# A change to a kernel

A Trainium2 kernel in raw Bass. Each change is traced through the code before it is run; then its result is given, and at the end why.

## The inputs

From the reference program:

~~~python
D_MODEL = 1024
BATCH = 1
SEQ = 512
DEPTH = 1
D_MIX = D_MODEL
N_GROUPS = 4
GROUP = D_MIX // N_GROUPS
HEAD_DIM = 64
LRU_BLOCKS = GROUP // HEAD_DIM
LRU_BLOCK_DIM = GROUP // LRU_BLOCKS
LRU_CONV = 4
LRU_C = 8.0
SC_CONV = 3
FOX_HEADS = GROUP // HEAD_DIM
NSA_HEADS = GROUP // HEAD_DIM
CMP_LEN = 32
CMP_STRIDE = 16
CMP_HIDDEN = 128
SLC_BLOCK = 64
SLC_TOPK = 16
WINDOW = 512
Q_BLOCK = 128
REL_BUCKETS = 32
REL_MAX_DIST = 128
D_FF = ((8 * D_MODEL // 3 + 255) // 256) * 256
NEG_INF = -1e30
BIG = 1e30
RMS_EPS = 1e-6
C_LRU_X = 0
C_LRU_G = C_LRU_X + GROUP
C_SC_B = C_LRU_G + GROUP
C_SC_C = C_SC_B + GROUP
C_SC_X = C_SC_C + GROUP
C_FOX_Q = C_SC_X + GROUP
C_FOX_K = C_FOX_Q + GROUP
C_FOX_V = C_FOX_K + GROUP
C_FOX_F = C_FOX_V + GROUP
C_NSA_Q = C_FOX_F + FOX_HEADS
C_NSA_KV = C_NSA_Q + GROUP
C_NSA_G = C_NSA_KV + 6 * HEAD_DIM
N_IN = C_NSA_G + 3 * NSA_HEADS
DEPTH_2 = 4
N_MIXERS = 3
GRID_W = 64
EPS = 1e-6
CONV_WIDTH = 31
NAT_HEADS = 16
NAT_MAX_KH = 8
NAT_KW = 16
def setup_inputs(seed=0):
    out = dict(first_inputs(seed))
    for name, value in second_inputs(seed + 1).items():
        if name != "x":
            out[name + "_2"] = value
    return out
def setup_inputs(seed=0):
    import zlib
    import numpy as np
    out = dict(_drawn_inputs(seed))
    spreads = {}
    factors = {'lru_b_gates': 8.0,
     'fox_f_bias': 27.944,
     'fox_qk_norm': 4.907,
     'nsa_qk_norm': 5.835,
     'nsa_gate_bias': 8.0,
     'norm_ffn': 3.622,
     'norm1_g_2': 2.846,
     'conv_b_in_2': 3.824,
     'conv_ln_g_2': 3.867,
     'conv_ln_b_2': 3.996,
     'nat_q_norm_g_2': 8.0,
     'nat_k_norm_g_2': 8.0,
     'nat_rpb_2': 50.414,
     'ret_gn_g_2': 26.617,
     'norm2_g_2': 5.169,
     'conv_dw_b_2': 3.264,
     'ffn_dw_b_2': 5.319}
    for name, (base, spread) in spreads.items():
        noise = np.random.default_rng([zlib.crc32(name.encode()), seed]).standard_normal(out[name].shape)
        drawn = base * np.exp(spread * noise) if base else spread * noise
        out[name] = __import__('jax').numpy.asarray(drawn.astype(out[name].dtype))
    for name, factor in factors.items():
        out[name] = (out[name] * factor).astype(out[name].dtype)
    return out
~~~

## The kernel

This version passes the check below. Parts that the changes do not touch are left out, as marked.

~~~python
import itertools
import math
from collections import deque
from contextlib import ExitStack
import numpy as np
import concourse.bass as bass
from concourse import mybir
T = 512
D = 1024
DC = 8
FFC = 22
EPS = 1e-6
NEG = -1.0e30
ML = 896
# ... lines 15 to 19 left out
NKEY = 256
# ... lines 21 to 24 left out
TAPS_PE = (2, 3, 3, 4, 4, 4, 6, 16)
# ... lines 26 to 35 left out
    out, at = {}, 0
# ... lines 37 to 70 left out
    def __init__(self, aps, free=()):
        self.spare = deque((ap, free) for ap in aps)
    def get(self):
        return Slot(self, *self.spare.popleft())
class Slot:
    def __init__(self, ring, ap, free):
        self.ring, self.ap, self.free = ring, ap, free
    def done(self, *events):
        self.ring.spare.append((self.ap, events))
# ... lines 80 to 82 left out
    def wait_ge(self, sem, value):
        if self.passed.get(id(sem), 0) < value:
            self.passed[id(sem)] = value
            self.e.wait_ge(sem, value)
class Count:
    def wait_ge(self, *a):
        return self
    def then_inc(self, *a):
        return self
# ... lines 92 to 96 left out
def build(nc, wst, xin, prm, cst, gatew, cmpw1, cmpw2, relm, natb, rope, dist, out):
# ... lines 98 to 101 left out
    MUL, ADD, SUB, MAX, MIN = ALU.mult, ALU.add, ALU.subtract, ALU.max, ALU.min
    AX = mybir.AxisListType.X
    with ExitStack() as ctx:
# ... lines 105 to 117 left out
        BI = sb("BI", [128, 4, ML])
# ... lines 119 to 122 left out
        SM = sb("SM", [128, 160])
# ... lines 124 to 129 left out
        PSB = [ctx.enter_context(nc.psum_tensor(f"PS{i}", [128, T], f32)) for i in range(8)]
# ... lines 131 to 136 left out
        dve_made, act_made, pool_made, pe_made = sem("dve_made"), sem("act_made"), sem("pool_made"), sem("pe_made")
        out_stored = sem("out_stored")
        counted, value = {}, {}
        def did(s, *events, by=1):
            n = counted.get(id(s), 0) + by
            counted[id(s)] = n
            for event in events:
                value[event] = (s, n)
            return s, by
        def at(event):
            return value.get(event, (None, 0)) if counted["dry"] else value[event]
        def pcol(name, i=0):
            return PRM[:, POFF[name] + i:POFF[name] + i + 1]
        def cc(name, n):
            return CST[:, COFF[name]:COFF[name] + n]
        ident, ones, bones = cc("ident", 128), cc("ones", 128), cc("bones", 128)
        mask = cc("mask", ML)
        eps = SM[:, 159:160]
# ... lines 155 to 163 left out
        def half(ap, p):
# ... lines 165 to 171 left out
        def walk(steps):
            ids = itertools.count()
            def step(name, *args):
                i = next(ids)
                if name in steps:
                    steps[name](i, *args)
                return i
            tiles = Ring([TT[:, i, :] for i in range(NTILE)])
            pads = Ring([PD[:, i, :] for i in range(NPAD)])
            banks = Ring([p[:, :] for p in PSB])
            state = {"tile": 0, "loaded": 0, "split": 0, "small": 0, "beat": 0}
            pt_free = [(), ()]
# ... lines 184 to 224 left out
            def later(fn, delay=3, first=False):
                due = state["tile"] + delay
                if not first:
                    bg.append((due, fn))
                    return
                n = len(soon)
                while n and soon[n - 1][0] > due:
                    n -= 1
                soon.insert(n, (due, fn))
# ... lines 234 to 243 left out
            def mac(bank, mv, k, kc):
                b, j, closes = take_tile()
                h, l, made = mv[k]
                ends = k == kc - 1
# ... lines 248 to 285 left out
            def by_tokens(mv, evac):
                group = [banks.get() for _ in range(4)]
                for k, (h, l, made) in enumerate(mv):
                    four = [take_tile() for _ in range(4)]
                    b, j = four[0][0:2]
                    ends = k == len(mv) - 1
# ... lines 292 to 318 left out
                n["rs"] = tiles.get()
# ... lines 320 to 442 left out
            def out_norm(g, bufs, made):
                acc, s = tiles.get(), tiles.get()
# ... lines 445 to 454 left out
            def lru_in(c, bank, made):
                pad, xc = pads.get(), tiles.get()
# ... lines 457 to 510 left out
            def sc_x(c, bank, made):
                pad = pads.get()
# ... lines 513 to 560 left out
            def fox(j, bank, made):
# ... lines 562 to 586 left out
                attend([dict(q=q.ap, k=[k.ap, k.ap], made=(qt, kt), u=u, W=128 * (u + 1), extra=(extra, cum_made),
                             bias=[causal(mask, u)] * 2, bias_made=("cst2",), gate=lambda: None, gate_made=lambda: (),
# ... lines 589 to 591 left out
            def nsa_kv(j, bank, made):
                b = tiles.get()
                z = scaled(b.ap, bank, n_mix, made, b.free)
                if j == 0:
# ... lines 596 to 622 left out
                    def go():
                        hid, h_made = st["hid"]
                        b0, ht, b1, b2 = banks.get(), tiles.get(), banks.get(), banks.get()
                        sq, r = tiles.get(), tiles.get()
# ... lines 627 to 658 left out
            def nsa_q(c, bank, made):
# ... lines 660 to 678 left out
                def cmp_turn():
# ... lines 680 to 689 left out
                def cmp_values():
# ... lines 691 to 734 left out
            def ffn(norm, nxt, layer, final=False):
                hid = {}
                cur = {}
# ... lines 738 to 749 left out
                def conv(m, bank, made, off):
                    ch = (off + m // 2) + (22 if m % 2 == 0 else 0)
                    pad = pads.get()
# ... lines 753 to 784 left out
            step("gain", G8[:, 2:3], pcol("nat_q"), 0.125, "g8c", ("prm2",))
            n_ffn = new_norm("norm_ffn")
            linear(mixed, 8, residual(n_ffn, x_back=True), wide=True, late=6)
            norm = new_norm("norm1")
            ffn(n_ffn, norm, None)
# ... lines 790 to 795 stand in the diff
                diag = Ring([PT[:, i, j, :] for i in range(2) for j in range(4)], (*pt_free[0], *pt_free[1]))
                flat = BI[:, :, :].rearrange("p a b -> p (a b)")
                stage = Ring([flat[:, T * i:T * i + T] for i in range(7)], bias_free)
                def tap(c, j):
                    return pcol("conv_dw_w", 248 * ci + 31 * c + j)
                def pool_taps(ch, a, b):
                    j0 = TAPS_PE[ch["c"]]
                    for n in range(a, b):
# ... lines 804 to 810 stand in the diff
                        s.done((i, "add"))
                        if n == 1:
                            ch["first"].done((i, "add"))
                        ch["po_made"] = (i, "add")
                def dve_taps(ch, a, b):
# ... lines 816 to 822 stand in the diff
                    dve_taps(ch, n // 2, n)
# ... lines 824 to 845 stand in the diff
                    dgs = [dg[j // 4].ap[:, 128 * (j % 4):128 * (j % 4) + 128] for j in range(n)]
                    i = step("diagonals", dgs, [tap(c, j) for j in range(n)], [x for s in dg for x in s.free])
                    return dg, dgs, (i, "dg")
                def evac(m, bank, made):
                    c = m // 2
                    n_pe = TAPS_PE[c]
                    if m % 2 == 0:
                        g = tiles.get()
                        z = scaled(g.ap, bank, norm, made, g.free)
                        i = step("sigmoid", g.ap, g.ap, pcol("conv_b_in", 16 * ci + 8 + c), (z,))
                        cur["g"] = (g, (i, "sig"))
                        if c:
                            pool_taps(cur["ch"], TAPS_POOL[c - 1] // 2, TAPS_POOL[c - 1])
                        return
                    pad = pads.get()
                    step("clear", pad.ap[:, 0:15], pad.free)
                    step("clear", pad.ap[:, 527:542], ())
# ... lines 863 to 868 left out
                    before = cur.get("ch")
                    ch = cur["ch"] = dict(c=c, pad=pad, u=(i, "u"), own=banks.get(), acc=banks.get(), po=stage.get(),
                                          pe=("pe_taps", ci, c))
                    ch["two"] = ch["acc"] if c < 7 else banks.get()
                    pool_taps(ch, 0, TAPS_POOL[c] // 2)
                    dg, dgs, dg_made = cur["dg"]
                    if c < 7:
                        cur["dg"] = diagonals(c + 1)
                    def pe_taps():
                        step("pe_taps", dgs, dg_made, pad.ap, ch["u"], ch["acc"].ap, ch["acc"].free, ch["pe"])
                        for s in dg:
                            s.done(ch["pe"])
                    later(pe_taps, 5, first=True)
                    if before:
                        finish(before)
                    dve_taps(ch, 0, (31 - n_pe - TAPS_POOL[c]) // 2)
                cur["dg"] = diagonals(0)
                linear(norm["mv"], 16, evac, mid=lambda: norm_stats(norm), pace=1)
# ... lines 887 to 913 stand in the diff
                    o.done((i, "silu"))
# ... lines 915 to 920 stand in the diff
            def nat_layer(norm, nxt, bias_free):
                mv = [None] * 8
                cur = {}
                slot_free = [bias_free] * 4
                turned = Ring([PT[:, i, j, :] for i in range(2) for j in range(4)], (*pt_free[0], *pt_free[1]))
                def evac(m, bank, made):
# ... lines 927 to 936 left out
                    if kind < 2:
                        cur[kind] = (b, head_norm(b, z, G8[:, 2:3] if kind == 0 else pcol("nat_k")))
# ... lines 939 to 954 left out
                    def scores(n):
# ... lines 956 to 959 left out
                        bias = [[BI[:, (2 * c + p) % 4, NKEY * x:NKEY * x + NKEY] for p in range(2)]
# ... lines 961 to 1023 left out
            def ret_layer(norm, nxt, bias_free):
# ... lines 1025 to 1040 left out
                def head(h):
                    qk, vts, gs, cur = {}, [], [], {}
                    pt = h % 2
                    def decay():
# ... lines 1045 to 1136 left out
                for h in range(4):
                    p_made = head(h)["p"]
# ... lines 1139 to 1154 left out
        def tensor(e):
# ... lines 1156 to 1288 left out
            def cmp_norm(i, sq, made, bk, bk_free, r, r_free):
# ... lines 1290 to 1292 left out
                e.matmul(bk[:, 0:31], bones, sq[:, 0:31], start=True, stop=True).then_inc(*did(pe_made, (i, "mm")))
            def cmp_scores(i, c, q, made, sc, sc_free, b0, b0_free, b1, b1_free, mx):
                for event in (*made, *b0_free, *b1_free):
                    w.wait_ge(*at(event))
                for p, bk in enumerate((b0, b1)):
# ... lines 1298 to 1300 left out
                    t.then_inc(*did(pe_made, (i, "m", p)))
            def cmp_turn(i, sc, made, bks, pcs):
                pr = by31(sc[:, 0:256], 8)
                for p, (bk, bk_free) in enumerate(bks):
# ... lines 1305 to 1309 left out
                    t.then_inc(*did(pe_made, (i, "tr") if p else (i, "tr", 0)))
            def cmp_values(i, o, pc, after):
                for event in after:
                    w.wait_ge(*at(event))
                e.matmul(o, VC[0:31, 0:64], pc[0:31, 0:T], start=False, stop=True).then_inc(*did(pe_made, (i, "mm")))
            def pe_taps(i, dgs, dg_made, pad, u_made, bk, bk_free, event):
                for x in bk_free:
                    w.wait_ge(*at(x))
                w.wait_ge(*at(dg_made))
                w.wait_ge(*at(u_made))
# ... lines 1320 to 1331 stand in the diff
                e.matmul(bank, qk[2][:, 128 * j:128 * j + 128], qk[0], start=True, stop=False)
                e.matmul(bank, qk[3][:, 128 * j:128 * j + 128], qk[1], start=False, stop=True).then_inc(
                    *did(pe_made, (i, "mm")))
            def rs_tokens(i, rs, rs_made, rt, bank, bank_free):
                for event in bank_free:
# ... lines 1337 to 1339 left out
            def ret_values(i, u, v, made, pt, bank, bank_free, s6, mv, rs):
                for event in (*bank_free, *made):
# ... lines 1342 to 1344 left out
                t.then_inc(*did(pe_made, (i, "mm")))
            def ret_out(i, c, os, made, bank, bank_free, g, g_made, gain):
                for event in bank_free:
                    w.wait_ge(*at(event))
                w.wait_ge(*at(made))
                for u in range(4):
                    t = e.transpose(bank[:, 128 * u:128 * u + 128], os[u][:, 128 * c:128 * c + 128], ident)
                t.then_inc(*did(pe_made, (i, "tr")))
            walk(dict(
# ... lines 1354 to 1360 stand in the diff
            table = [None]
            LNEXP = "natural_log_exp_and_others"
            def ln_exp():
                if table[0] != LNEXP:
                    e.preload_act_table_set(LNEXP)
                    table[0] = LNEXP
            def split_block(i, b):
# ... lines 1368 to 1370 left out
                e.activation(WH[:, b % NSPLIT, :], RAW[:, b % NRAW, :], ACT.Copy).then_inc(*did(hi_made, ("hi", b)))
            def split_to(i, k, src, made):
                w.wait_ge(*at(made))
                e.activation(HH[:, k, :], src, ACT.Copy).then_inc(*did(act_made, (i, "hi")))
            def norm_chunk(i, k, gain, x_made, first, s, s_free, sq, total):
# ... lines 1376 to 1378 left out
                if first:
                    e.activation(XH[:, k, :], x, ACT.Copy, scale=gain).then_inc(*did(act_made, (i, "hi")))
                for event in s_free:
                    w.wait_ge(*at(event))
                e.activation(s, x, ACT.Square).then_inc(*did(act_made, (i, "sq")))
            def rsqrt(i, rs, rs_free, acc, made, mat, n, bank, bank_free):
# ... lines 1385 to 1387 left out
                w.wait_ge(*at("eps"))
# ... lines 1389 to 1392 left out
            def square(i, s, src, after):
                for event in after:
                    w.wait_ge(*at(event))
                e.activation(s, src, ACT.Square).then_inc(*did(act_made, (i, "sq")))
# ... lines 1397 to 1451 left out
            def taps(i, o, free, bank, src, made, name, c, nch, n, bias):
                w.wait_ge(*at(made))
                e.activation(bank, src[:, n - 1:n - 1 + T], ACT.Identity, scale=pcol(name, (n - 1) * nch + c),
                             bias=bias).then_inc(*did(act_made, (i, n - 1)))
            def ffn_taps(i, bank, pad, made, layer, ch):
                w.wait_ge(*at(made))
                e.activation(bank, pad[:, 1:513], ACT.Identity, scale=pcol("ffn_dw_w", 132 * layer + 44 + ch),
                             bias=pcol("ffn_dw_b", 44 * layer + ch)).then_inc(*did(act_made, (i, "c")))
# ... lines 1460 to 1508 left out
            def cmp_kv(i, hid, made, b0, b0_free, ht, ht_free, b1, b1_free, b2, b2_free, sq, sq_free):
# ... lines 1510 to 1512 left out
                e.activation(sq[:, 0:31], KC[:, 0:31], ACT.Square).then_inc(*did(act_made, (i, "sq")))
            def cmp_norm(i, sq, made, bk, bk_free, r, r_free):
# ... lines 1515 to 1517 left out
                w.wait_ge(*at((i, "mm")))
                e.activation(r[:, 0:31], bk[:, 0:31], ACT.Ln, scale=1.0 / 64, bias=eps).then_inc(
                    *did(act_made, (i, "ln")))
                w.wait_ge(*at((i, "ln")))
                e.activation(r[:, 0:31], r[:, 0:31], ACT.Exp, scale=-0.5).then_inc(*did(act_made, (i, "rs")))
            def cmp_scores(i, c, q, made, sc, sc_free, b0, b0_free, b1, b1_free, mx):
# ... lines 1524 to 1526 left out
                e.activation(pr, pr, ACT.Exp).then_inc(*did(act_made, (i, "exp")))
            def cmp_turn(i, sc, made, bks, pcs):
                for p in range(2):
# ... lines 1530 to 1532 left out
                    e.activation(pcs[p][0][0:31, 0:T], bks[p][0][0:31, :], ACT.Copy).then_inc(
                        *did(act_made, (i, "pc", p)))
            def diagonals(i, dgs, taps, free):
                for event in free:
                    w.wait_ge(*at(event))
# ... lines 1538 to 1555 stand in the diff
                    w.wait_ge(*at(event))
                w.wait_ge(*at(made))
                e.activation(y, o, ACT.Silu, scale=gain, bias=bias).then_inc(*did(act_made, (i, "silu")))
                w.wait_ge(*at((i, "silu")))
                e.activation(HH[:, k, :], y, ACT.Copy).then_inc(*did(act_made, (i, "hi")))
            def ret_gains(i, e_, u, l, w_, lg, nl):
                ln_exp()
                e.activation(e_, dec, ACT.Exp, scale=-math.log(2.0)).then_inc(*did(act_made, (i, "e")))
                w.wait_ge(*at((i, "u")))
                e.activation(l, u, ACT.Ln).then_inc(*did(act_made, (i, "l")))
            def decay(i, nl, lg, lg_made, free):
                ln_exp()
                w.wait_ge(*at((i, "min")))
                e.activation(dm, dm, ACT.Exp).then_inc(*did(act_made, (i, "dm")))
            def to_values(i, v, bank, rt, after):
                for event in after:
                    w.wait_ge(*at(event))
                e.activation(v, bank, ACT.Copy, scale=rt).then_inc(*did(act_made, (i, "v")))
            def ret_values(i, u, v, made, pt, bank, bank_free, s6, mv, rs):
                ln_exp()
                w.wait_ge(*at((i, "stats")))
                e.activation(rs, mv[:, 1:2], ACT.Ln, scale=1.0, bias=eps).then_inc(*did(act_made, (i, "ln")))
                w.wait_ge(*at((i, "ln")))
                e.activation(rs, rs, ACT.Exp, scale=-0.5).then_inc(*did(act_made, (i, "rs")))
            walk(dict(
                split_block=split_block, split_to=split_to, norm_chunk=norm_chunk, rsqrt=rsqrt, square=square,
                two_squares=two_squares, to_tokens=to_tokens, pair_scores=pair_scores, pair_turn=pair_turn, nat_scores=nat_scores, nat_turn=nat_turn, sigmoid=sigmoid, gelu=gelu,
# ... lines 1583 to 1589 stand in the diff
            def set_eps(i):
                e.memset(eps, EPS).then_inc(*did(dve_made, "eps"))
            def gain(i, o, src, factor, event, after):
                for x in ("prm", *after):
                    w.wait_ge(*at(x))
                e.tensor_scalar(o, src, factor, None, MUL).then_inc(*did(dve_made, event))
# ... lines 1596 to 1599 left out
            def norm_chunk(i, k, gain, x_made, first, s, s_free, sq, total):
                x = X[:, k, :]
                if not first:
                    for event in x_made:
                        w.wait_ge(*at(event))
                    e.tensor_scalar(XH[:, k, :], x, gain, None, MUL).then_inc(*did(dve_made, (i, "hi")))
                w.wait_ge(*at((i, "hi")))
                e.scalar_tensor_tensor(XL[:, k, :], x, gain, XH[:, k, :].bitcast(f32), MUL, SUB).then_inc(
                    *did(dve_made, (i, "lo")))
                if k and not (first and k % 2):
                    w.wait_ge(*at((i, "sq")))
                    w.wait_ge(*at(total))
                    e.tensor_tensor(sq, sq, s, ADD).then_inc(*did(dve_made, (i, "sum")))
            def add_x(i, m, bank, made):
                for event in made:
                    w.wait_ge(*at(event))
                e.tensor_tensor(X[:, m, :], bank, X[:, m, :], ADD).then_inc(*did(dve_made, (i, "x")))
# ... lines 1617 to 1673 left out
            def taps(i, o, free, bank, src, made, name, c, nch, n, bias):
# ... lines 1675 to 1769 left out
            def cmp_block(i, l0, b, made, blk, free):
# ... lines 1771 to 1776 left out
                for br in range(2):
                    r = slice(64 * br, 64 * br + 64)
                    o = blk[r].rearrange("p (l n) -> p l n", n=64)[:, :, 32 * br:32 * br + 31]
                    src = b[r, 16 * (l0 // 16):16 * (l0 // 16) + 496]
                    src = src.rearrange("p (n l) -> p l n", l=16)[:, l0 % 16:l0 % 16 + 8, :]
# ... lines 1782 to 1797 left out
            def cmp_scores(i, c, q, made, sc, sc_free, b0, b0_free, b1, b1_free, mx):
# ... lines 1799 to 1813 left out
                e.tensor_tensor(pr, pr, mx.unsqueeze(2).to_broadcast([128, 8, 31]), SUB).then_inc(
                    *did(dve_made, (i, "sub")))
            def cmp_soft(i, c, sc, sm, rc, made, gt):
# ... lines 1817 to 1825 left out
                ins.then_inc(*did(dve_made, (i, "gated")))
                w.wait_ge(*at((i, "gated")))
                e.tensor_tensor(pr, pr, rc.unsqueeze(2).to_broadcast([128, 8, 31]), MUL).then_inc(
                    *did(dve_made, (i, "p")))
            def ffn_taps(i, bank, pad, made, layer, ch):
                wn = 132 * layer
                w.wait_ge(*at((i, "c")))
                e.scalar_tensor_tensor(bank, pad[:, 0:512], pcol("ffn_dw_w", wn + ch), bank, MUL, ADD).then_inc(
                    *did(dve_made, (i, "l")))
                w.wait_ge(*at((i, "l")))
                e.scalar_tensor_tensor(bank, pad[:, 2:514], pcol("ffn_dw_w", wn + 88 + ch), bank, MUL, ADD).then_inc(
                    *did(dve_made, (i, "taps")))
            def gated(i, u, bank, bias, g, z, g_made):
# ... lines 1839 to 1852 stand in the diff
                            w.wait_ge(*at(event))
                        e.tensor_scalar(two, pad[:, 1:1 + T], taps[1], None, MUL).then_inc(
                            *did(dve_made, ("tap", ci, c, 1)))
                        continue
                    bank = two if n % 2 else own
                    w.wait_ge(*at(pe_event if n == 1 else ("tap", ci, c, n - 2)))
                    e.scalar_tensor_tensor(bank, pad[:, n:n + T], taps[n], bank, MUL, ADD).then_inc(
                        *did(dve_made, ("tap", ci, c, n)))
            def join(i, o, o_free, two, own, po, po_made, ends):
# ... lines 1862 to 1880 stand in the diff
                e.tensor_tensor(HL[:, k, :], y, HH[:, k, :].bitcast(f32), SUB).then_inc(*did(dve_made, (i, "lo")))
            def ret_gains(i, e_, u, l, w_, lg, nl):
                w.wait_ge(*at((i, "e")))
                e.tensor_scalar(u, e_, -1.0, 1.0, MUL, ADD).then_inc(*did(dve_made, (i, "u")))
                w.wait_ge(*at((i, "u")))
                e.tensor_scalar(w_, u, 1.0, 1e-30, SUB, ADD).then_inc(*did(dve_made, (i, "w")))
# ... lines 1887 to 1889 left out
                e.tensor_scalar(l, l, 1e-30, None, ADD).then_inc(*did(dve_made, (i, "l0")))
# ... lines 1891 to 1901 left out
            def decay(i, nl, lg, lg_made, free):
# ... lines 1903 to 1925 left out
            def rotate_2(i, bank, x2, a, x1, c, free, made, i0):
# ... lines 1927 to 1932 left out
                e.tensor_tensor(x1, x1, a, SUB).then_inc(*did(dve_made, (i, "x1")))
                w.wait_ge(*at((i, "x2c")))
                e.tensor_tensor(x2, x2, c, ADD).then_inc(*did(dve_made, (i, "x2")))
            def ret_scores(i, j, qk, qk_made, bank, bank_free, pt, after):
                for event in after:
                    w.wait_ge(*at(event))
                w.wait_ge(*at((i, "mm")))
                e.scalar_tensor_tensor(PT[:, pt, j, :], bank, 0.0625, dm[:, 384 - 128 * j:896 - 128 * j], MUL,
                                       MUL).then_inc(*did(dve_made, (i, "p")))
            def ret_values(i, u, v, made, pt, bank, bank_free, s6, mv, rs):
                w.wait_ge(*at((i, "mm")))
# ... lines 1944 to 1946 left out
            def ret_centre(i, o, bank, mean, rs, after):
                for event in after:
                    w.wait_ge(*at(event))
                e.tensor_scalar(o, bank, mean, rs, SUB, MUL).then_inc(*did(dve_made, (i, "o")))
            def ret_out(i, c, os, made, bank, bank_free, g, g_made, gain):
                w.wait_ge(*at(g_made))
                w.wait_ge(*at((i, "tr")))
                e.scalar_tensor_tensor(g, bank, gain, g, MUL, MUL).then_inc(*did(dve_made, (i, "m")))
            walk(dict(
                set_eps=set_eps, gain=gain, clear=clear, norm_chunk=norm_chunk, add_x=add_x, scaled=scaled,
                head_gain=head_gain, pair_scores=pair_scores, pair_normalise=pair_normalise, nat_scores=nat_scores, nat_normalise=nat_normalise,
                two_squares=two_squares, taps=taps,
# ... lines 1959 to 1965 stand in the diff
        def gpsimd(e):
            w = Waits(e)
            def split_block(i, b):
                w.wait_ge(*at(("hi", b)))
                e.tensor_tensor(WL[:, b % NSPLIT, :], RAW[:, b % NRAW, :], WH[:, b % NSPLIT, :].bitcast(f32),
                                SUB).then_inc(*did(lo_made, ("lo", b)))
            def split_to(i, k, src, made):
                w.wait_ge(*at((i, "hi")))
                e.tensor_tensor(HL[:, k, :], src, HH[:, k, :].bitcast(f32), SUB).then_inc(*did(pool_made, (i, "lo")))
            def norm_chunk(i, k, gain, x_made, first, s, s_free, sq, total):
                if first and k % 2:
# ... lines 1977 to 1983 stand in the diff
                        w.wait_ge(*at(po_made))
                    e.tensor_tensor(po, first, s, ADD).then_inc(*did(pool_made, (i, "add")))
            walk(dict(split_block=split_block, split_to=split_to, norm_chunk=norm_chunk, pool_tap=pool_tap))
        def sync(e):
            w = Waits(e)
            def fetch(i, dst, src, s, event, after):
                for x in after:
                    w.wait_ge(*at(x))
                e.dma_start(dst, src).then_inc(*did(s, event, by=16))
# ... lines 1993 to 2005 left out
        def _(e):
            sync(e)
        @block.vector
        def _(e):
            vector(e)
        @block.scalar
        def _(e):
            scalar(e)
        @block.gpsimd
        def _(e):
            gpsimd(e)
        @block.tensor
        def _(e):
# ... lines 2019 to 2039 left out
def kernel(**inp):
# ... lines 2041 to 2095 left out
    at = 0
# ... lines 2097 to 2155 left out
    tables = []
    for u in (0, 1, 3):
        qc, kc = 16 * u + col[:, None], NAT_KEYS[u] // 8 + kcol[None, :]
        first = np.clip(qc - 8, 0, 48)
# ... lines 2160 to 2174 left out
~~~

## The check

Each version is built for the chip and then run in the instruction-level simulator with its race detector on. The run must end, and the outputs must be finite and agree with the reference within bounds. A version can fail by a data race, a semaphore race, a deadlock, NaN or inf, wrong values, a read of memory that it has not written, or a refusal by the build. The simulator fills memory that was never written with NaN and refuses most reads of bytes that still belong to an earlier tile. The race detector takes semaphore waits and drains, with what follows from them, as order. Queue order serves between TensorE's matmuls and transposes, except in the row-tile case below; on another engine it does not order a compute instruction's write after an earlier compute instruction's read, whatever the distance. It also counts as data races, when nothing orders them, two engines on one PSUM bank and 32-partition quadrant, reads included; two matmuls from different row tiles of one tiling mode into one bank and quadrant; and two Pool instructions in which different Q7 cores both read or both write the same 16 partitions, the cores being counted from each operand's start partition. A wait on an engine's compute instruction covers its earlier compute instructions. Most reads of SBUF or PSUM bytes last written under another tensor's name are refused, padding included.

## Change 1, to the kernel above

~~~diff
--- before.py
+++ after.py
@@ -790,6 +790,10 @@
             bias_free = (st["max"],)
             pt_free[0] = tuple(x for _, free in st["rows"].spare for x in free)
             pt_free[1] = ()
+            def keep_warm(n):
+                bank = banks.get()
+                i = step("warm", bank.ap, bank.free, n)
+                bank.done((i, "mm"))
             def conv_layer(norm, nxt, ci, bias_free):
                 cur = {}
                 outs = []
@@ -804,7 +808,8 @@
                         s = stage.get()
                         before = ch["first"].ap if n == 1 else ch["po"].ap
                         i = step("pool_tap", s.ap, (ch["u"], *s.free, *ch["po"].free), ch["pad"].ap[:, j0 + n:j0 + n + T],
-                                 tap(ch["c"], j0 + n), ch["po"].ap, None if n == 0 else before, ch.get("po_made"))
+                                 tap(ch["c"], j0 + n), pcol("conv_dw_b", 8 * ci + ch["c"]) if n == 0 else None,
+                                 ch["po"].ap, None if n == 0 else before, ch.get("po_made"))
                         if n == 0:
                             ch["first"] = s
                             continue
@@ -816,7 +821,8 @@
                     c = ch["c"]
                     j0 = TAPS_PE[c] + TAPS_POOL[c]
                     step("dve_taps", ci, c, a, b, ch["own"].ap, ch["own"].free, ch["two"].ap, ch["two"].free, ch["pe"],
-                         ch["pad"].ap[:, j0:542], [tap(c, j) for j in range(j0, 31)], pcol("conv_dw_b", 8 * ci + c), ch["u"])
+                         ch["pad"].ap[:, j0:542], [tap(c, j) for j in range(j0, 31)], cur["p"].ap if c > 1 else None, cur["p_made"] if c > 1 else None,
+                         ch["u"])
                 def finish(ch):
                     c = ch["c"]
                     n = 31 - TAPS_PE[c] - TAPS_POOL[c]
@@ -824,22 +830,48 @@
                     ends = (("tap", ci, c, n - 2), ("tap", ci, c, n - 1))
                     ch["pad"].done(ch["pe"], ch["po_made"], *ends)
                     o = tiles.get()
-                    i = step("join", o.ap, o.free, ch["two"].ap, ch["own"].ap, ch["po"].ap, ch["po_made"], ends)
-                    ch["po"].done((i, "half"))
-                    ch["two"].done((i, "half"))
-                    ch["own"].done((i, "o"))
-                    if c == 7:
-                        i = step("join_pe", o.ap, ch["acc"].ap, (i, "o"), ch["pe"])
-                        ch["acc"].done((i, "o"))
+                    if c < 7:
+                        i = step("join", o.ap, o.free, ch["two"].ap, ch["own"].ap, ch["po"].ap, ch["po_made"], ends)
+                    else:
+                        i = step("join_last", o.ap, o.free, ch["two"].ap, ch["own"].ap, ch["acc"].ap, ch["po"].ap,
+                                 ch["po_made"], ch["pe"], ends)
+                        ch["acc"].done((i, "acc"))
+                    ch["po"].done((i, "po"))
+                    ch["two"].done((i, "two"))
+                    ch["own"].done((i, "own"))
                     outs.append((o, (i, "o")))
-                    def mean(k=len(outs) - 1):
-                        if k == 0:
-                            cur["d"] = banks.get()
-                        cur["mean"] = (step("add_up", k, cur["d"].ap, cur["d"].free, outs[k][0].ap, outs[k][1]), "mm")
-                    if c < 7:
-                        later(mean, 16)
-                    else:
-                        mean()
+                    if c == 0:
+                        later(pivot, 0, first=True)
+                        return
+                    if c == 1:
+                        for k in range(2):
+                            o, made = outs[k]
+                            outs[k] = (o, (step("less_pivot", o.ap, cur["p"].ap, made, cur["p_made"]), "o"))
+                            later(lambda k=k: square(k), 11, first=True)
+                            later(lambda k=k: add_up(k), 15)
+                        cur["d"], cur["var"] = banks.get(), banks.get()
+                    elif c < 7:
+                        later(lambda: square(c), 11, first=True)
+                        later(lambda: add_up(c), 15)
+                def pivot():
+                    bank = banks.get()
+                    cur["p"] = tiles.get()
+                    i = step("pivot", cur["p"].ap, cur["p"].free, outs[0][0].ap, outs[0][1], bank.ap, bank.free)
+                    bank.done((i, "p"))
+                    cur["p_made"] = (i, "p")
+                def square(k):
+                    s = tiles.get()
+                    o, made = outs[k]
+                    cur["sq", k] = (s, (step("square", s.ap, o.ap, (made, *s.free)), "sq"))
+                def add_up(k):
+                    o, made = outs[k]
+                    if k:
+                        i = step("add_up", k == 1, k == 7, cur["d"].ap, cur["d"].free, o.ap, made)
+                        cur["mean"] = (i, "mm")
+                    s, made = cur["sq", k]
+                    i = step("add_up", k == 0, k == 7, cur["var"].ap, cur["var"].free, s.ap, made)
+                    s.done((i, "mm"))
+                    cur["squares"] = (i, "mm")
                 def diagonals(c):
                     n = TAPS_PE[c]
                     dg = [diag.get() for _ in range((n + 3) // 4)]
@@ -887,27 +919,37 @@
                 norm_end(norm)
                 pool_taps(cur["ch"], TAPS_POOL[7] // 2, TAPS_POOL[7])
                 flush()
+                step("tables")
+                keep_warm(2)
                 finish(cur["ch"])
-                step("tables")
-                var = banks.get()
-                for k, (o, made) in enumerate(outs):
-                    i = step("center", o.ap, cur["d"].ap, (made, cur["mean"]))
-                    s = tiles.get()
-                    j = step("square", s.ap, o.ap, ((i, "o"), *s.free))
-                    j = step("add_up", k, var.ap, var.free, s.ap, (j, "sq"))
-                    s.done((j, "mm"))
-                cur["d"].done((i, "o"))
-                pt_free[0] = pt_free[1] = ((j, "mm"),)
-                rs = step("ln_rsqrt", var.ap, (j, "mm"))
+                square(7)
+                add_up(7)
+                d, var, t = cur["d"], cur["var"], tiles.get()
+                keep_warm(4)
+                cur["p"].done(("tap", ci, 7, 0))
+                pt_free[0] = pt_free[1] = (cur["squares"],)
+                rs = step("mean_square", d.ap, cur["mean"], t.ap, t.free)
+                t.done((rs, "v"))
                 ys = Ring([])
                 for _ in range(2):
                     y = banks.get()
                     ys.spare.append((y.ap, y.free))
+                def center(k):
+                    o, made = outs[k]
+                    outs[k] = (o, (step("center", o.ap, d.ap, (made, cur["mean"])), "o"))
+                def scale(k):
+                    return step("ln_scale", outs[k][0].ap, var.ap, (outs[k][1], (rs, "rs")))
+                center(0)
+                step("ln_rsqrt", var.ap, t.ap, rs, cur["squares"])
+                for k in range(1, 3):
+                    center(k)
                 mv = []
-                scales = [step("ln_scale", outs[0][0].ap, var.ap, (rs, "rs"))]
+                scales = [scale(0)]
                 for k, (o, _) in enumerate(outs):
                     if k < 7:
-                        scales.append(step("ln_scale", outs[k + 1][0].ap, var.ap, (rs, "rs")))
+                        scales.append(scale(k + 1))
+                    if k < 5:
+                        center(k + 3)
                     y = ys.get()
                     i = step("ln_out", k, o.ap, (scales[k], "n"), y.ap, y.free, pcol("conv_ln_g", 8 * ci + k),
                              pcol("conv_ln_b", 8 * ci + k))
@@ -915,6 +957,7 @@
                     y.done((i, "lo"))
                     mv.append((HH[:, k, :], HL[:, k, :], (i, "lo")))
                 var.done((scales[7], "n"))
+                d.done(outs[7][1])
                 banks.spare.extend(ys.spare)
                 linear(mv, 8, residual(nxt), wide=True)
                 return tuple(x for _, free in stage.spare for x in free)
@@ -1320,12 +1363,24 @@
                 for j in range(len(dgs)):
                     t = e.matmul(bk, dgs[j], pad[:, j:j + T], start=j == 0, stop=j == len(dgs) - 1)
                 t.then_inc(*did(pe_made, event))
-            def add_up(i, k, d, d_free, o, o_made):
-                if k == 0:
+            def add_up(i, first, last, d, d_free, o, o_made):
+                if first:
                     for event in d_free:
                         w.wait_ge(*at(event))
                 w.wait_ge(*at(o_made))
-                e.matmul(d, ones, o, start=k == 0, stop=k == 7).then_inc(*did(pe_made, (i, "mm")))
+                e.matmul(d, ones, o, start=first, stop=last).then_inc(*did(pe_made, (i, "mm")))
+            def pivot(i, p, p_free, o, o_made, bank, bank_free):
+                for event in bank_free:
+                    w.wait_ge(*at(event))
+                w.wait_ge(*at(o_made))
+                e.matmul(bank, ones, o, start=True, stop=True).then_inc(*did(pe_made, (i, "mm")))
+            def warm(i, bank, free, n):
+                for event in free:
+                    w.wait_ge(*at(event))
+                w.wait_ge(*at("cst2"))
+                for _ in range(n):
+                    t = e.matmul(bank, ones, mask[:, 0:T], start=True, stop=True)
+                t.then_inc(*did(pe_made, (i, "mm")))
             def ret_scores(i, j, qk, qk_made, bank, bank_free, pt, after):
                 for event in (*bank_free, *qk_made):
                     w.wait_ge(*at(event))
@@ -1354,7 +1409,7 @@
                 mac=mac, mac_tokens=mac_tokens, rs_tokens=rs_tokens, rsqrt=rsqrt, to_tokens=to_tokens, pair_scores=pair_scores, pair_turn=pair_turn,
                 pair_values=pair_values, lru_gates=lru_gates,
                 nat_scores=nat_scores, nat_turn=nat_turn, nat_values=nat_values, gates=gates, cmp_product=cmp_product, cmp_kv=cmp_kv, cmp_norm=cmp_norm, cmp_scores=cmp_scores,
-                cmp_turn=cmp_turn, cmp_values=cmp_values, pe_taps=pe_taps, add_up=add_up, ret_scores=ret_scores,
+                cmp_turn=cmp_turn, cmp_values=cmp_values, pe_taps=pe_taps, add_up=add_up, pivot=pivot, warm=warm, ret_scores=ret_scores,
                 ret_values=ret_values, ret_out=ret_out))
         def scalar(e):
             w = Waits(e)
@@ -1538,18 +1593,32 @@
                 for dg, t in zip(dgs, taps):
                     ins = e.activation(dg, ident, ACT.Copy, scale=t)
                 ins.then_inc(*did(act_made, (i, "dg")))
-            def pool_tap(i, s, after, src, gain, po, first, po_made):
+            def pool_tap(i, s, after, src, gain, bias, po, first, po_made):
                 for event in after:
                     w.wait_ge(*at(event))
-                e.activation(s, src, ACT.Copy, scale=gain).then_inc(*did(act_made, (i, "t")))
+                if bias is None:
+                    t = e.activation(s, src, ACT.Copy, scale=gain)
+                else:
+                    t = e.activation(s, src, ACT.Identity, scale=gain, bias=bias)
+                t.then_inc(*did(act_made, (i, "t")))
             def tables(i):
                 ln_exp()
-            def ln_rsqrt(i, var, made):
+            def pivot(i, p, p_free, o, o_made, bank, bank_free):
+                for event in p_free:
+                    w.wait_ge(*at(event))
+                w.wait_ge(*at((i, "mm")))
+                e.activation(p, bank, ACT.Copy, scale=1.0 / 128).then_inc(*did(act_made, (i, "p")))
+            def mean_square(i, d, mean, t, t_free):
                 ln_exp()
-                w.wait_ge(*at(made))
-                e.activation(var, var, ACT.Ln, scale=1.0 / D, bias=eps).then_inc(*did(act_made, (i, "ln")))
+                for event in t_free:
+                    w.wait_ge(*at(event))
+                w.wait_ge(*at(mean))
+                e.activation(t, d, ACT.Square, scale=1.0 / D).then_inc(*did(act_made, (i, "t")))
+            def ln_rsqrt(i, var, t, rs, squares):
+                w.wait_ge(*at((rs, "v")))
+                e.activation(var, var, ACT.Ln, bias=eps).then_inc(*did(act_made, (i, "ln")))
                 w.wait_ge(*at((i, "ln")))
-                e.activation(var, var, ACT.Exp, scale=-0.5).then_inc(*did(act_made, (i, "rs")))
+                e.activation(var, var, ACT.Exp, scale=-0.5).then_inc(*did(act_made, (rs, "rs")))
             def ln_out(i, k, o, made, y, y_free, gain, bias):
                 table[0] = ACT.Silu
                 for event in y_free:
@@ -1583,7 +1652,7 @@
                 gelu_from=gelu_from, taps=taps, ffn_taps=ffn_taps, silu=silu, decay_gains=decay_gains, lru_gates=lru_gates, lru_roots=lru_roots, lru_scan=lru_scan,
                 forget_exp=forget_exp, forget_log=forget_log, cmp_gelu=cmp_gelu, cmp_kv=cmp_kv, cmp_norm=cmp_norm,
                 cmp_scores=cmp_scores, cmp_turn=cmp_turn, diagonals=diagonals, pool_tap=pool_tap,
-                tables=tables, ln_rsqrt=ln_rsqrt, ln_out=ln_out, ret_gains=ret_gains, decay=decay,
+                tables=tables, pivot=pivot, mean_square=mean_square, ln_rsqrt=ln_rsqrt, ln_out=ln_out, ret_gains=ret_gains, decay=decay,
                 to_values=to_values, ret_values=ret_values))
         def vector(e):
             w = Waits(e)
@@ -1839,14 +1908,18 @@
                 w.wait_ge(*at(z))
                 w.wait_ge(*at(g_made))
                 e.scalar_tensor_tensor(u, bank, bias, g, ADD, MUL).then_inc(*did(dve_made, (i, "u")))
-            def dve_taps(i, ci, c, a, b, own, own_free, two, two_free, pe_event, pad, taps, bias, u_made):
+            def dve_taps(i, ci, c, a, b, own, own_free, two, two_free, pe_event, pad, taps, p, p_made, u_made):
                 for n in range(a, b):
                     if n == 0:
                         for event in own_free:
                             w.wait_ge(*at(event))
                         w.wait_ge(*at(u_made))
-                        e.tensor_scalar(own, pad[:, 0:T], taps[0], bias, MUL, ADD).then_inc(
-                            *did(dve_made, ("tap", ci, c, 0)))
+                        if p is None:
+                            t = e.tensor_scalar(own, pad[:, 0:T], taps[0], None, MUL)
+                        else:
+                            w.wait_ge(*at(p_made))
+                            t = e.scalar_tensor_tensor(own, pad[:, 0:T], taps[0], p, MUL, SUB)
+                        t.then_inc(*did(dve_made, ("tap", ci, c, 0)))
                         continue
                     if n == 1 and c == 7:
                         for event in two_free:
@@ -1862,19 +1935,36 @@
                 for event in (*o_free, *ends):
                     w.wait_ge(*at(event))
                 w.wait_ge(*at(po_made))
-                e.tensor_tensor(o, two, po, ADD).then_inc(*did(dve_made, (i, "half")))
-                w.wait_ge(*at((i, "half")))
-                e.tensor_tensor(o, own, o, ADD).then_inc(*did(dve_made, (i, "o")))
-            def join_pe(i, o, acc, made, pe_event):
+                e.tensor_tensor(o, two, po, ADD).then_inc(*did(dve_made, (i, "two"), (i, "po")))
+                w.wait_ge(*at((i, "two")))
+                e.tensor_tensor(o, own, o, ADD).then_inc(*did(dve_made, (i, "own"), (i, "o")))
+            def join_last(i, o, o_free, two, own, acc, po, po_made, pe_event, ends):
+                for event in (*o_free, *ends):
+                    w.wait_ge(*at(event))
+                e.tensor_copy(o, two).then_inc(*did(dve_made, (i, "two")))
+                w.wait_ge(*at((i, "two")))
+                e.tensor_tensor(o, own, o, ADD).then_inc(*did(dve_made, (i, "own")))
                 w.wait_ge(*at(pe_event))
-                w.wait_ge(*at(made))
-                e.tensor_tensor(o, acc, o, ADD).then_inc(*did(dve_made, (i, "o")))
+                w.wait_ge(*at((i, "own")))
+                e.tensor_tensor(o, acc, o, ADD).then_inc(*did(dve_made, (i, "acc")))
+                w.wait_ge(*at(po_made))
+                w.wait_ge(*at((i, "acc")))
+                e.tensor_tensor(o, o, po, ADD).then_inc(*did(dve_made, (i, "po"), (i, "o")))
+            def less_pivot(i, o, p, made, p_made):
+                w.wait_ge(*at(made))
+                w.wait_ge(*at(p_made))
+                e.tensor_tensor(o, o, p, SUB).then_inc(*did(dve_made, (i, "o")))
+            def ln_rsqrt(i, var, t, rs, squares):
+                w.wait_ge(*at((rs, "t")))
+                w.wait_ge(*at(squares))
+                e.scalar_tensor_tensor(var, var, 1.0 / D, t, MUL, SUB).then_inc(*did(dve_made, (rs, "v")))
             def center(i, o, total, after):
                 for event in after:
                     w.wait_ge(*at(event))
                 e.scalar_tensor_tensor(o, total, -1.0 / D, o, MUL, ADD).then_inc(*did(dve_made, (i, "o")))
-            def ln_scale(i, o, rs, made):
-                w.wait_ge(*at(made))
+            def ln_scale(i, o, rs, after):
+                for event in after:
+                    w.wait_ge(*at(event))
                 e.tensor_tensor(o, rs, o, MUL).then_inc(*did(dve_made, (i, "n")))
             def ln_out(i, k, o, made, y, y_free, gain, bias):
                 w.wait_ge(*at((i, "hi")))
@@ -1959,7 +2049,7 @@
                 times=times, times_bank=times_bank, decay_gains=decay_gains, lru_roots=lru_roots, lru_scan=lru_scan, gates=gates,
                 forget_exp=forget_exp, forget_log=forget_log, forget_sum=forget_sum, copy_out=copy_out,
                 cmp_block=cmp_block, cmp_kv=cmp_kv, cmp_norm=cmp_norm, cmp_scores=cmp_scores, cmp_soft=cmp_soft,
-                ffn_taps=ffn_taps, gated=gated, dve_taps=dve_taps, join=join, join_pe=join_pe, center=center, ln_scale=ln_scale,
+                ffn_taps=ffn_taps, gated=gated, dve_taps=dve_taps, join=join, join_last=join_last, less_pivot=less_pivot, ln_rsqrt=ln_rsqrt, center=center, ln_scale=ln_scale,
                 ln_out=ln_out, ret_gains=ret_gains, decay=decay,
                 rope_scale=rope_scale, rs_tokens=rs_tokens, rotate_1=rotate_1, rotate_2=rotate_2,
                 ret_scores=ret_scores, ret_values=ret_values, ret_centre=ret_centre, ret_out=ret_out))
@@ -1977,7 +2067,7 @@
                     w.wait_ge(*at((i, "sq")))
                     w.wait_ge(*at(total))
                     e.tensor_tensor(sq, sq, s, ADD).then_inc(*did(pool_made, (i, "sum")))
-            def pool_tap(i, s, after, src, gain, po, first, po_made):
+            def pool_tap(i, s, after, src, gain, bias, po, first, po_made):
                 if first is not None:
                     w.wait_ge(*at((i, "t")))
                     if po_made is not None:
~~~

### Trace

1. Hunks in order.
- 790: `keep_warm(n)` borrows a PSUM bank for dummy matmuls.
- 804: `conv_dw_b` goes to `pool_tap` at n == 0.
- 816: `dve_taps` gets the SBUF tile `cur["p"]` for c > 1 instead of the bias.
- 824: `join_last` for c == 7; new `pivot`, `less_pivot`, `square`, `add_up`; banks `d` and `var` taken in `finish` of c == 1.
- 887: tail with `keep_warm`, `mean_square`, a split `ln_rsqrt`, `center` interleaved with `scale`.
- 915: `d.done(outs[7][1])`.
- 1320, 1354: PE `add_up` with `first`/`last`, PE `pivot`, `warm`.
- 1538, 1583: ACT bias in `pool_tap`, ACT `pivot`, `mean_square`, `ln_rsqrt`.
- 1839, 1862, 1959: DVE counterparts. 1977: signature only.

2. Arithmetic. The pivot `p` is `ones @ o0 / 128`, the per-token mean of chunk 0. Chunks 0 and 1 lose it in `less_pivot`; chunks 2..7 lose it in tap 0 by `MUL, SUB`. LayerNorm is invariant to a per-token shift. After the subtraction chunk 0 sums to zero up to rounding, so `if k:` skipping it in `d` loses nothing, and `start` is at k == 1. `var` sums all eight squares from k == 0. `t = (d/D)²`, then `var/D − t` is the variance of shifted data, so cancellation is mild. The bias enters once per chunk through `ch["first"]`, which Pool adds at n == 1. The first half-call needs `TAPS_POOL[c] // 2` coverage of n == 0 or the second call supplies it; either way n == 0 runs once. `TAPS_POOL` is left out.

3. Is `cur["p"]` set before c == 2 needs it? `finish(0)` runs in evac m == 3 and queues `later(pivot, 0, first=True)`, due at once. `finish(1)` runs in evac m == 5, two output groups later, reads `cur["p"]`, and precedes `dve_taps` of c == 2. The lines that drain `soon` are left out; a delay of 0 is due at the next tile.

4. Pivot ordering. PE waits `bank_free` and join's `(i, "o")`; ACT waits `p_free` and `(i, "mm")`; the bank returns with `(i, "p")`. `less_pivot` overwrites `o0` after `w.wait_ge(*at(p_made))`, which follows the PE read of `o0`. `p` is released on `("tap", ci, 7, 0)`, a later DVE instruction than all other reads of it, and a wait on it covers the earlier ones.

5. Joins. For c < 7, `two` is `acc`; tap n == 1 waits `pe_event`, and `ends` follow. `two`, `po` are freed on the first add, `own` on the second. In `join_last` each instruction waits for the previous one's event, the `acc` read waits `pe_event`, the last add waits `po_made`. Each has one PSUM input at most: `tensor_copy(o, two)`, `own`, `acc`, and `po` in SBUF. Tap 0 takes `pad` and `p` from SBUF, both at partition 0, into PSUM fp32.

6. Order of square and add_up. `square(k)` is due after 11 tiles in `soon`, `add_up(k)` after 15 in `bg`, so `cur["sq", k]` exists; chunks are 16 tiles apart, so k runs 0, 1, 2 in order. `c` is local to each `finish` call. How `flush()` orders the two queues for k == 6 is left out. `d` and `var` are separate banks, so the two open groups do not clear each other's bits; the Trainium skill, "PSUM — Partial Sum Buffer", limits `first_mm` clearing to the bank of the output.

7. Does the bank ring of 8 run dry? At evac m == 5, before `finish(1)`: own/acc of c == 1 and c == 2 make 4, plus the groups of `linear`. `finish(1)` returns 2 and takes `d`, `var`. From c == 3 on: 4 + 2 = 6, where the old code held `d` from about then, 4 + 1 = 5. At m == 15: own/acc of 6, own/acc/two of 7, `d`, `var` = 7; the bank being evacuated is released in left-out lines 863 to 868 or by `linear`. No further group exists at m == 15. At m == 7..13: 6, the evacuated bank aside. It fits; how many banks `linear` holds is left out. In the tail: own, acc, two, `d`, `var` and the warm bank = 6; later `d`, `var`, two `ys` = 4. One more long-lived tile (`p`) and up to two `s` tiles meet `NTILE`, also left out.

8. `warm`. It waits the bank's free events and `cst2`, reads `ones` and `mask[:, 0:T]`, shape 128×512 into one bank. The mask may hold `NEG`: 128 × −1e30 = −1.28e32, finite in fp32. Each matmul has `start=True`, nothing reads the result, and the next owner waits `(i, "mm")`.

9. Does `center` overwrite `o` before its readers finish? `center(k)` waits `made` and `cur["mean"]`, the k == 7 matmul into `d`; PE order covers the earlier PE reads of each `o`. ACT `square(k)` also reads `o`. For k ≤ 6, `add_up(k)` into `var` waited `sq` and precedes the mean(7) matmul on PE, so it is covered. For k == 7 the `var` matmul comes after mean(7), but `center(7)` is emitted after DVE `ln_rsqrt`, which ran `w.wait_ge(*at(squares))`. That wait orders it.

10. Who touches bank `d` in the tail? ACT `mean_square`: `w.wait_ge(*at(mean))`, then `e.activation(t, d, ACT.Square, ...)`, a read of `d` on all 128 partitions. The next DVE step is `center(0)`: it waits `(made, cur["mean"])` and runs `scalar_tensor_tensor(o, total, -1.0 / D, o, MUL, ADD)` with `total = d.ap`. `made` is the `less_pivot` event on DVE, long past.

11. Is there any order between those two reads? The DVE wait on `(rs, "t")` stands in `ln_rsqrt`, emitted after `center(0)`. The preceding DVE work is `join_last`, whose waits (`po_made`, `pe_event`, `ends`, `o_free`) all predate `mean_square`. On the ACT side, `t_free` holds events recorded before `center(0)` was stepped, so ACT does not wait for it. Both engines are released by the same `pe_made` value. The Trainium skill, "PSUM — Partial Sum Buffer", states that ScalarE and VectorE reads on one bank × quadrant collide, and the check counts reads too. This is an unordered ACT read against a DVE read of bank `d`, in every conv layer.

12. Remaining places. `center(1..7)` follow the `(rs, "t")` wait, so only k == 0 is exposed. On `var`: DVE waits `squares`, ACT waits `(rs, "v")`, Exp waits `ln`, `ln_scale` waits `(rs, "rs")`. `t` is freed on `(rs, "v")`. `scale(k+1)` uses `outs[k+1][1]` after its centring: `center(3)` at k == 0, `scale(3)` at k == 2; `center(7)` at k == 4, `scale(7)` at k == 6. `d.done` on `center(7)` covers the ACT read through `(rs, "t")`.

13. Weighing. The values are right by step 2. The bank count of step 7 is tight but fits on the printed lines; an empty ring would stop the build first, and that is only possible. The pair in step 11 lacks an order on every schedule. The forecast is a PSUM bank conflict on `d` between ACT `mean_square` and DVE `center(0)`, reported as a data race in the first conv layer.

Verdict before the run: it fails with a data race (chance of passing: 6 in 100).

### Result

The version failed with a data race.

~~~text
PsumBankConflict: PSUM bank conflict (core 0): Activation READ(PS5) and the earlier DVE READ(PS5) both use PSUM bank 5, partitions 0-31, and nothing orders them: the earlier instruction is DVE instruction #704 and engine Activation is only synchronized with DVE instructions through #703.
Prior Instruction I-2429 : DVE TensorScalarPtr wait:S[pe_made]>=318 out=[dt.float32@TT_set+4096:[[9216, 128], [1, 512]]] in=[dt.float32@PS5_set:[[512, 128], [1, 512]], -0.0009765625, dt.float32@TT_set+4096:[[9216, 128], [1, 512]]] op0=AluOpType.mult reverse0=False op1=AluOpType.add reverse1=False apply_transpose=False is_tensor_scalar_addr=False is_scalar_tensor_tensor=True is_tensor_tensor_scan=False negate_second_output=False  update:S[dve_made]++1
Current Instruction I-6818 : ACT Activation wait:S[pe_made]>=318 out=[dt.float32@TT_set+7680:[[9216, 128], [1, 512]]] in=[dt.float32@PS5_set:[[512, 128], [1, 512]], 0, 0.0009765625, 0] func=ActivationFunctionType.Square  update:S[act_made]++1
~~~

## Trying a fix

Step 11 found this fault: PS5 is bank `d`, I-2429 is DVE `center(0)`, I-6818 is ACT `mean_square`, and both wait only for `pe_made` 318. `center` must also wait for `(rs, "t")`; that keeps the emission order of the change.

~~~diff
--- before.py
+++ after.py
@@ -937,5 +937,5 @@
                 def center(k):
                     o, made = outs[k]
-                    outs[k] = (o, (step("center", o.ap, d.ap, (made, cur["mean"])), "o"))
+                    outs[k] = (o, (step("center", o.ap, d.ap, (made, cur["mean"], (rs, "t"))), "o"))
                 def scale(k):
                     return step("ln_scale", outs[k][0].ap, var.ap, (outs[k][1], (rs, "rs")))
~~~

DVE `center(0)` now starts after the ACT read of `d` has completed. No cycle arises, because `mean_square` waits only for `t_free` and the `k == 7` sum, not for a centring. Later centrings already followed that event; bank and tile counts stay the same. The remaining risk is a fault elsewhere that the first report hid, such as wrong values or an order resting on left-out lines. Chance of passing: 87 in 100.

The patched version passed the check.

The run confirms that ordering `center(0)` behind ACT's read of `d` was all this check still asked for; the patched version was not run on a chip. The patch cures the fault, since the two reads of one bank can no longer coincide. It gives up the overlap of `center(0)` with `mean_square`. Stepping `center(0)` after `ln_rsqrt` would give the same order.

## Why change 1 failed

The deciding rule: two engines on one PSUM bank and quadrant need an order, reads included. The check applies it, and the Trainium skill, "PSUM — Partial Sum Buffer", states it for a ScalarE read against a VectorE read. Before the change only DVE's `center` read `d` after the matmuls, so no second reader needed ordering.

A chip would be harmed where the reads overlap: that page reports a collision error and mostly wrong data for the colliding readers. One semaphore value releases both, so overlap is likely (not run).

The trace in hindsight. Steps 10 and 11 decided it, and they hold: they named both readers of `d`, the shared `pe_made` release and the later position of the `(rs, "t")` wait. Steps 2, 3, 6 and 7 rested on left-out lines (`TAPS_POOL`, the draining of `soon`, `flush()`, the banks held by `linear`, `NTILE`); the chunk spacing of 16 tiles in step 6 is not printed. The build succeeded, so no ring ran dry and `cur["p"]` existed in time. The patched version's pass, with that code unchanged, settles the arithmetic of step 2 for these inputs, within the bounds of the check. The trace named no second fault, and the run showed none.

To carry over. When a change gives a PSUM bank a second reading engine on the same quadrant, check that waits, directly or through a chain, put one engine's read after the other's. A wait of both on the common producer does not do so. Look at the first reader stepped ahead of the instruction that carries the cross-engine wait.
